# A change to a kernel

A Trainium2 kernel in raw Bass. Each change is traced through the code before it is run; then its result is given, and at the end why.

## The inputs

From the reference program:

~~~python
D_MODEL = 1024
BATCH = 1
SEQ = 2048
DEPTH = 1
PL_DIM = 256
MIX_WIDTH = D_MODEL
DIFF_WIDTH = MIX_WIDTH // 2
RWKV_WIDTH = MIX_WIDTH - DIFF_WIDTH
DIFF_HEAD_DIM = 64
DIFF_HEADS = DIFF_WIDTH // (2 * DIFF_HEAD_DIM)
RWKV_HEAD = 64
RWKV_HEADS = RWKV_WIDTH // RWKV_HEAD
D_DECAY_LORA = 64
D_AAA_LORA = 64
D_GATE_LORA = 160
IN_COLS = 3 * DIFF_WIDTH + 3 * RWKV_WIDTH
ROPE_THETA = 10000.0
Q_BLOCK = 128
NORM_EPS = 1e-6
SUBLN_EPS = 1e-5
GN_EPS = 64e-5
N_GROUPS = 4
EXPERTS_PER_GROUP = 8
N_EXPERTS = N_GROUPS * EXPERTS_PER_GROUP
TOP_K = 2
D_EXPERT = 512
MOE_BLOCK = 128
MAX_POS_OFFSET = 1024
kernel_name = "hymba_diffattn_rwkv7_hmoe_block"
~~~

The reference program's inputs, by name, type and shape:

~~~text
x: float32 [1, 2048, 1024]
p: float32 [1, 1, 2048, 256]
positions: int32 [1, 2048]
attn_norm_g: float32 [1, 1024]
w_in: float32 [1, 1024, 3072]
q_norm_g: float32 [1, 64]
k_norm_g: float32 [1, 64]
lambda_q1: float32 [1, 64]
lambda_k1: float32 [1, 64]
lambda_q2: float32 [1, 64]
lambda_k2: float32 [1, 64]
diff_out_g: float32 [1, 128]
mu_rkv: float32 [1, 3, 512]
mu_wag: float32 [1, 3, 1024]
w0: float32 [1, 512]
w_lora_a: float32 [1, 1024, 64]
w_lora_b: float32 [1, 64, 512]
a0: float32 [1, 512]
a_lora_a: float32 [1, 1024, 64]
a_lora_b: float32 [1, 64, 512]
g_lora_a: float32 [1, 1024, 160]
g_lora_b: float32 [1, 160, 512]
k_k: float32 [1, 512]
k_a: float32 [1, 512]
r_k: float32 [1, 8, 64]
gn_w: float32 [1, 512]
gn_b: float32 [1, 512]
w_out: float32 [1, 1024, 1024]
moe_norm_g: float32 [1, 1024]
w_group: float32 [1, 1024, 4]
w_expert_router: float32 [1, 4, 1024, 8]
w_gate: float32 [1, 32, 1024, 512]
w_up: float32 [1, 32, 1024, 512]
w_down: float32 [1, 32, 512, 1024]
w_pl: float32 [1, 256, 1024]
pl_norm_g: float32 [1, 1024]
pl_gate_norm_g: float32 [1, 1024]
w_pl_gate: float32 [1, 1024, 1024]
~~~

## The kernel

This version passes the check below. Parts that the changes do not touch are left out, as marked.

~~~python
import math
from contextlib import ExitStack, nullcontext
import numpy as np
import concourse.bass as bass
from concourse import mybir
F32 = mybir.dt.float32
I32 = mybir.dt.int32
BF16 = mybir.dt.bfloat16
U32 = mybir.dt.uint32
ALU = mybir.AluOpType
ACT = mybir.ActivationFunctionType
AX = mybir.AxisListType
P = 128
SEQ, D = 2048, 1024
TILES = SEQ // P
KD = D // P
QKV = 1536
RW = 512
# ... lines 19 to 21 left out
DH = 64
# ... lines 23 to 25 left out
BANK = 512
# ... lines 27 to 33 left out
def phase_project(nc, t, ident):
# ... lines 35 to 47 left out
    Z = {key: n for n, key in enumerate(order)}
    NAMES = (("zr",), ("q", "k"), ("v",), ("zk", "zv"))
    BANKS = 4
    def by_scalar(key):
        return key[0] in ("g", "q") or (key[0] == "v" and key[1] % 2 == 0)
    ACT_EV = {key: n + 1 for n, key in enumerate(k for k in order if by_scalar(k))}
    DVE_EV = {key: n + 1 for n, key in enumerate(k for k in order if not by_scalar(k))}
# ... lines 55 to 59 left out
    with ExitStack() as ctx:
        sb = lambda n, s, d=F32: ctx.enter_context(nc.sbuf_tensor(n, s, d))
# ... lines 62 to 139 left out
        def _(sp):
# ... lines 141 to 221 left out
            sp.wait_ge(ev_dve, DVE_EV[("a", TILES - 1)])
# ... lines 223 to 271 left out
        def _(act):
# ... lines 273 to 301 left out
            def evac(key):
                act.wait_ge(z_done, Z[key] + 1)
                wait_free_stage(act, key)
                n = STAGED[key]
                nc.scalar.copy(stage[n % Z_STAGES][:], pZ[:, Z[key] % BANKS, :]).then_inc(ev_act, 1)
                act.wait_ge(ev_act, ACT_EV[key])
                act.sem_inc(staged[n % Z_STAGES], 1)
            def lora_out(i):
                for name in ("w", "a"):
                    n = STAGED[(name, i)]
                    act.wait_ge(ev_dve, DVE_EV[(name, i)])
# ... lines 313 to 363 left out
            for i in range(TILES):
# ... lines 365 to 370 left out
                act.wait_ge(ev_dve, DVE_EV[("k", i)])
# ... lines 372 to 385 left out
        def _(dve):
# ... lines 387 to 405 left out
            def evac(key):
                n = STAGED[key]
                dve.wait_ge(z_done, Z[key] + 1)
                wait_free_stage(dve, key)
                bank = pZ[:, Z[key] % BANKS, :]
                if key[0] in ("w", "a"):
                    nc.vector.tensor_tensor(stage[n % Z_STAGES][:], bank, bias[:, ("w", "a").index(key[0]), :], ALU.add).then_inc(ev_dve, 1)
                else:
                    nc.vector.tensor_copy(stage[n % Z_STAGES][:], bank).then_inc(ev_dve, 1)
                    dve.wait_ge(ev_dve, DVE_EV[key])
                    dve.sem_inc(staged[n % Z_STAGES], 1)
            def evac_mixed(name, i):
                now, past = STAGED[(name, i)], STAGED[(name + "_past", i)]
                bank = pZ[:, Z[(name, i)] % BANKS, :]
# ... lines 420 to 424 left out
                nc.vector.tensor_tensor(stage[now % Z_STAGES][:], bank, stage[past % Z_STAGES][:], ALU.subtract).then_inc(ev_dve, 1)
                dve.wait_ge(ev_dve, DVE_EV[(name, i)])
# ... lines 427 to 505 left out
            def rotate(i):
# ... lines 507 to 514 left out
                half = [P, 32, h]
# ... lines 516 to 519 left out
                nc.vector.tensor_reduce(qss[:], qsq[:], AX.X, ALU.add).then_inc(qss_done, 1)
# ... lines 521 to 527 left out
                nc.vector.tensor_tensor(q3, q3, qrs[:].unsqueeze(2).broadcast_to([P, 16, DH]), ALU.mult).then_inc(rot_done, 1)
            for i in range(TILES):
                dve.wait_ge(z_done, Z[("k", i)] + 1)
                nc.vector.tensor_copy(qk[i % 2][:, BANK:D], pZ[:, Z[("k", i)] % BANKS, :]).then_inc(ev_dve, 1)
                dve.wait_ge(ev_dve, DVE_EV[("k", i)])
# ... lines 533 to 547 left out
        def _(pe):
# ... lines 549 to 555 left out
            def free_bank(key):
                n = Z[key] - BANKS
                if n >= 0:
                    if by_scalar(order[n]):
                        pe.wait_ge(ev_act, ACT_EV[order[n]])
                    else:
                        pe.wait_ge(ev_dve, DVE_EV[order[n]])
                return pZ[:, Z[key] % BANKS, :]
            def chunk(p, i, name, c):
                m = p * TILES + i
                bank = free_bank((name, i))
                for k in range(KD):
                    if i == 0 and k % KP == 0:
                        pe.wait_ge(w_low, W_ORDER.index(c) * W_PIECES + k // KP + 1)
# ... lines 570 to 658 left out
def phase_attention(nc, t, ident, ahead, spent=()):
# ... lines 660 to 681 left out
    with ExitStack() as ctx:
        sb = lambda n, s, d=F32: ctx.enter_context(nc.sbuf_tensor(n, s, d))
        sem = lambda n: t["semctx"].enter_context(nc.semaphore(n))
# ... lines 685 to 693 left out
        sums = [sb(f"prob_sums{s}", [P, 3, 2]) for s in range(2)]
# ... lines 695 to 704 left out
        consts = sem("B_consts"); half = sem("B_half"); gained = sem("B_gain"); lam_s = sem("B_lam_sum"); lam_e = sem("B_lam_exp")
# ... lines 706 to 717 left out
        def _(sp):
# ... lines 719 to 733 left out
            def load_ahead(i, n):
                name, src = (("sig", t["lo"][0]), ("a", t["lo"][1]), ("z", t["zn"]), ("rkv", t["zr"]))[n]
                sp.dma_start(ahead[name][i][:], src[i * P:(i + 1) * P, :]).then_inc(ahead["z_in"][i], 16)
            def load_params():
                for name in ("k_k", "k_a", "r_k"):
                    src = t[name].rearrange("h n -> (h n)") if name == "r_k" else t[name]
                    sp.dma_start(ahead[name][:], src.partition_broadcast(P)).then_inc(par_in, 16)
# ... lines 741 to 754 left out
        def _(pool):
# ... lines 756 to 762 left out
            def first_sums():
                z, rkv = ahead["z"][0], ahead["rkv"][0]
                pool.wait_ge(ahead["z_in"][0], 512)
                for c in (1, 0, 2):
                    cols = slice(c * RW, (c + 1) * RW)
# ... lines 768 to 786 left out
        def _(act):
# ... lines 788 to 816 left out
            def turned(n):
                for h, u in combined_beside(n):
                    copy_aT(h, u)
                    if u == 0 and h >= 1:
                        take_o(h - 1)
# ... lines 822 to 833 left out
        def _(dve):
            dve.wait_ge(consts, 1)
            nc.vector.tensor_copy(mask_h[:], mask[:])
            nc.vector.tensor_copy(ident_h[:], ident[:]).then_inc(half, 1)
# ... lines 838 to 843 left out
            nc.vector.tensor_reduce(lsum[:], lprod[:], AX.X, ALU.add).then_inc(lam_s, 1)
# ... lines 845 to 849 left out
            def maxima(n):
# ... lines 851 to 853 left out
                if c == 0:
                    nc.vector.tensor_reduce(now, scores_of(n, W[g][c]), AX.X, ALU.max, negate=True).then_inc(max_done, 1)
# ... lines 856 to 906 left out
        def _(pe):
            pe.wait_ge(half, 1)
# ... lines 909 to 971 left out
HV = 8
CK = 64
# ... lines 974 to 976 left out
class Events:
    def __init__(self, sem, names):
        self.sem, self.at = sem, {n: k + 1 for k, n in enumerate(names)}
        assert len(self.at) == len(names)
        self.n, self.seen = len(names), 0
    def value(self, name, step):
        return self.nth(self.at[name], step)
    def nth(self, k, step):
        return step * self.n + (self.n + k)
    def in_order(self, name):
        assert self.at[name] == self.seen % self.n + 1, (name, self.seen % self.n)
        self.seen += 1
# ... lines 989 to 1005 stand in the diff
QUARTER = P // 4
CHUNKS = (slice(0, CK), slice(CK, 2 * CK))
def bank_of(name):
    return MAIN_JOBS.index(name) % BANKS if name in MAIN_JOBS else BANKS + PREP_JOBS.index(name) % 2
def before_in_bank(name):
    k = PE_JOBS.index(name)
    for back, names in ((0, PE_JOBS[:k]), (1, PE_JOBS[k:])):
        same = [other for other in names if bank_of(other) == bank_of(name)]
        if same:
            return same[-1], back
def ahead_inputs(nc, ctx, top):
    sem = lambda n: ctx.enter_context(nc.semaphore(n))
    at = [top + k * KD * BANK * 4 for k in range(2)]
# ... lines 1019 to 1023 left out
def ahead_masks(nc, mixes, masks, ahead):
    right = lambda n, shape, d=F32: masks.enter_context(nc.sbuf_tensor(n, shape, d, side="right"))
    ahead["mix"] = [mixes.enter_context(nc.sbuf_tensor(f"d_mix{s}", [P, D], F32, side="right")) for s in range(2)]
# ... lines 1027 to 1032 left out
def make_masks(pool, ahead, made):
    cst, maskG, maskC, i64, ind, bits = (ahead[n] for n in ("cst", "maskG", "maskC", "i64", "ind", "bits"))
    pool.iota(bits[:, 0, :], pattern=[[0, CK]], base=0, channel_multiplier=1)
    pool.iota(bits[:, 1, :], pattern=[[1, CK]], base=0, channel_multiplier=0).then_inc(made, 1)
# ... lines 1037 to 1056 left out
def make_levels(nc, dve, ahead, made):
    bits, lv = ahead["bits"], ahead["lv"]
# ... lines 1059 to 1063 left out
    for b in range(len(LEVELS)):
# ... lines 1065 to 1069 left out
        nc.vector.tensor_tensor(lv[:, b, :], lv[:, b, :], bits[:, 1, :], ALU.mult)
        dve.drain()
def phase_rwkv(nc, t, ident, ahead):
    with ExitStack() as ctx:
        sb = lambda n, s, d=F32: ctx.enter_context(nc.sbuf_tensor(n, s, d))
        sem = lambda n: t["semctx"].enter_context(nc.semaphore(n))
        two = lambda n, s, d=F32: [sb(f"{n}{k}", s, d) for k in range(2)]
        z, rkv, sig, a = (ahead[n] for n in ("z", "rkv", "sig", "a")); g = two("c_g", [P, RW])
        k_k, k_a, r_k, kk0, cst, maskG, maskC, i64, ind, lv = (ahead[n] for n in ("k_k", "k_a", "r_k", "kk0", "cst", "maskG", "maskC", "i64", "ind", "lv"))
        gn_w = sb("c_gnw", [P, RW]); gn_b = sb("c_gnb", [P, RW])
        Pt = sb("c_P", [P, RW]); iP = sb("c_invP", [P, RW]); cumsb = sb("c_cum", [P, RW]); Pex = sb("c_Pex", [P, RW])
# ... lines 1081 to 1092 stand in the diff
        y = sb("c_y", [P, RW]); s1 = sb("c_s1", [P, HV]); s2 = sb("c_s2", [P, HV]); rsy = sb("c_rsy", [P, HV]); yo = sb("c_yo", [P, RW])
        tiny = sb("c_tiny", [P, HV])
        ps = ctx.enter_context(nc.psum_tensor("p_ring", [P, 8, BANK], F32))
        z_in = ahead["z_in"]; g_in = [sem(f"C_g_in{k}") for k in range(2)]; par = sem("C_params"); o_out = sem("C_out")
        cs_p = sem("C_zero_state"); passed = t["passed"] = sem("passed")
        PE = Events(sem("C_pe"), PE_JOBS); AC = Events(sem("C_act"), ACT_EV)
        DV = Events(sem("C_dve"), DVE_EV); PO = Events(sem("C_pool"), POOL_EV)
        block = ctx.enter_context(nc.Block())
        def bank(name):
            return ps[:, bank_of(name), :]
# ... lines 1103 to 1120 left out
        def _(sp):
            for dst, name in ((gn_w, "gn_w"), (gn_b, "gn_b")):
                sp.dma_start(dst[:], t[name].partition_broadcast(P)).then_inc(par, 16)
            def after(e, name, i):
                sp.wait_ge(e.sem, e.value(name, i))
# ... lines 1126 to 1128 left out
            def load_third(i, k, c, dst, name):
                if i >= TILES:
                    return load_w_out(i - TILES, k, c + (0 if name == "zn" else 3))
                p, cols = slice(k * QUARTER, (k + 1) * QUARTER), slice(c * RW, (c + 1) * RW)
                sp.dma_start(dst[i % 2][p, cols], t[name][i * P + k * QUARTER:i * P + (k + 1) * QUARTER, cols]).then_inc(z_in[i % 2], 16)
# ... lines 1134 to 1141 left out
            def store(i, k):
                p = slice(k * P // 2, (k + 1) * P // 2)
                sp.dma_start(t["mix"][(i - 1) * P + k * P // 2:(i - 1) * P + (k + 1) * P // 2, RW:2 * RW], yo[p, :]).then_inc(o_out, 16)
# ... lines 1145 to 1148 left out
            for i in range(TILES):
                after(PE, "pc", i - 1)
                after(PO, "ex", i - 1)
                for k, job in enumerate(("G3b", "G1b", "G2b", "Tr0")):
                    after(PE, job, i)
                    load_lora(i + 2, k, 0, sig)
                after(DV, "kp", i - 1)
                for k, job in enumerate(("X1a", "X1b", "Wa", "TX1a")):
                    after(PE, job, i)
                    load_third(i + 2, k, 1, z, "zn")
                for k, job in enumerate(("TX1b", "Wb", "Tr1", "X2a")):
# ... lines 1160 to 1177 stand in the diff
                        after(PE, job, i)
                        load_g(i, k)
                for k, job in enumerate(("X4b", "pc", "TX4a", "TX4b")):
                    after(PE, job, i)
                    load_third(i + 2, k, 2, z, "zn")
                after(PO, "bv", i - 1)
                after(DV, "bon", i - 1)
                after(AC, "vcopy", i - 1)
                for k, job in enumerate(("T0", "Tr4", "X5a", "X5b")):
                    after(PE, job, i)
                    load_third(i + 2, k, 2, rkv, "zr")
            sp.wait_ge(o_out, 32 * (TILES - 1))
            for s in range(2):
                sp.dma_start(ahead["mix"][s][:], t["mix"][s * P:(s + 1) * P, :]).then_inc(ahead["mix_in"][s], 16)
            for i in (TILES - 1, TILES):
                after(PO, "out", i)
                store(i, 0)
                store(i, 1)
            sp.wait_ge(o_out, 32 * (TILES + 1))
        @block.gpsimd
# ... lines 1198 to 1204 stand in the diff
                    if group(name) in what:
                        PO.in_order(name)
                        make().then_inc(PO.sem, 1)
                    else:
                        PO.in_order(name)
                        pool.drain().then_inc(PO.sem, 1)
                def mul(out, x0, x1, op=ALU.mult):
                    return lambda: pool.tensor_tensor(out, x0, x1, op)
                real = "prep" in what
                added = isinstance(i, int) and i < 0
                r_, k_, v_ = (slice(c * RW, (c + 1) * RW) for c in range(3))
# ... lines 1216 to 1223 left out
                if real:
                    pool.wait_ge(AC.sem, AC.value("cumsb", i))
                ev("ex", mul(cumsb[:], cumsb[:], sig[n][:], ALU.subtract))
                ev("rkv", pool.drain if added else mul(rkv[n][:, v_], rkv[n][:, v_], z[n][:, v_], ALU.add))
                pool.drain()
                ev("Rh", mul(Rh[:], rkv[n][:, r_], Pt[:]))
                if real:
                    pool.wait_ge(DV.sem, DV.value("kp", i))
                    pool.tensor_tensor(rk[:], rkv[n][:, r_], kp[:], ALU.mult)
                    pool.drain()
                ev("rk", mul(rk[:], rk[:], r_k[:]))
                if real:
# ... lines 1236 to 1249 stand in the diff
                    pool.tensor_tensor(tiny[:], s2[:], cst[:, 0, :], ALU.mult)
                    pool.drain()
                    pool.tensor_tensor(tiny[:], tiny[:], cst[:, 1, :], ALU.add)
                    pool.drain()
                ev("rsy", mul(rsy[:], tiny[:], cst[:, 2, :], ALU.pow))
                if "tail" in what:
                    pool.wait_ge(par, 16 * 2)
                    pool.wait_ge(DV.sem, DV.value("yn", i))
# ... lines 1258 to 1265 left out
                if real:
                    pool.wait_ge(DV.sem, DV.value("bon", i))
                ev("bv", lambda: pool.tensor_tensor(heads(bv[n][:]), heads(rkv[n][:, 2 * RW:3 * RW]), bon[:].unsqueeze(2).broadcast_to([P, HV, DH]), ALU.mult))
# ... lines 1269 to 1271 left out
        def _(act):
            def step(i, s, what, j):
                n = 1 - s
                def ev(name, make, *waits):
                    if group(name) in what:
                        for e, other in waits:
                            act.wait_ge(e.sem, e.value(other, i))
                        AC.in_order(name)
                        make().then_inc(AC.sem, 1)
                    else:
                        AC.in_order(name)
                        act.drain().then_inc(AC.sem, 1)
                def evac(name, out, src=None, waits=()):
                    b = bank(name)
                    ev(name, lambda: nc.scalar.copy(out, src(b) if src else b), (PE, name), *waits)
                def four(b):
                    return b.rearrange("p (h n) -> p h n", h=4)
                def narrow(b):
                    return b[:, 0:4 * CK].rearrange("p (h n) -> p h n", h=4)
                def tr(level):
                    evac(f"Tr{level}", TP[:].rearrange("p j c n -> p (j c n)"))
                def w_(f):
                    evac(f"W{f}", WU[:, half(f), :, :].rearrange("p h a d -> p h (a d)"), four)
# ... lines 1295 to 1301 stand in the diff
                w_("a")
                w_("b")
                tr(1)
                if "prep" in what:
                    act.wait_ge(PE.sem, PE.value("cum", i))
                    act.wait_ge(PO.sem, PO.value("Kh", i - 1)) if not (isinstance(i, int) and i < 0) else None
                    act.wait_ge(DV.sem, DV.value("Bh", i - 1)) if not (isinstance(i, int) and i < 0) else None
                    nc.scalar.activation(Pt[:], bank("cum"), ACT.Exp, scale=-DECAY)
                ev("P", lambda: nc.scalar.activation(iP[:], bank("cum"), ACT.Exp, scale=DECAY))
                ev("cumsb", lambda: nc.scalar.copy(cumsb[:], bank("cum")))
                x_(2, "a")
                x_(2, "b")
                ev("sqk", lambda: nc.scalar.activation(sq[:], kk0[:], ACT.Square), (PO, "kk0"))
                tr(2)
                x_(3, "a")
                x_(3, "b")
                evac("Y0", Y0[:])
                ev("Pex", lambda: nc.scalar.activation(Pex[:], cumsb[:], ACT.Exp, scale=-DECAY), (PO, "ex"))
                tr(3)
                x_(4, "a")
                x_(4, "b")
                ev("pc", lambda: nc.scalar.activation(pc[n][:], bank("pc")[:, 0:8].rearrange("p (a c) -> p a c", c=2), ACT.Exp, scale=-DECAY),
# ... lines 1324 to 1334 stand in the diff
        @block.vector
        def _(dve):
            dve.wait_ge(cs_p, 1)
            def step(i, s, what, j):
                n = 1 - s
                started = not (isinstance(i, int) and i < 0)
                def ev(name, make, *waits):
# ... lines 1342 to 1348 stand in the diff
                    else:
                        DV.in_order(name)
                        dve.drain().then_inc(DV.sem, 1)
                def fill_T(name, level, f):
                    def make():
                        src = bank(name)[:, 0:4 * CK].rearrange("p (h n) -> p h n", h=4)
# ... lines 1355 to 1360 stand in the diff
                                                             maskC[:].rearrange("p k n -> p (k n)").unsqueeze(1).broadcast_to([P, 4, P]), ALU.mult),
                       (PE, name))
                if "main" in what:
                    dve.wait_ge(PO.sem, PO.value("T_init", i - 1))
                def state(c):
                    def make():
                        nc.vector.tensor_tensor(St[:], bank(f"S{c}")[:, 0:4 * DH].rearrange("p (a d) -> p a d", d=DH), NN[:, c, :, :], ALU.add)
                        dve.drain()
                        dst = S[n][1] if c == 0 else S[s][0]
                        return nc.vector.tensor_tensor(dst[:], St[:], pc[n][:, :, c:c + 1].broadcast_to([P, 4, DH]), ALU.mult)
                    ev(f"S{c}", make, (PE, f"S{c}"))
                for f in AB:
                    fill_T(f"G3{f}", 0, f)
                for f in AB:
                    masked(f"G1{f}", AR1, f)
                for f in AB:
                    masked(f"G2{f}", AR2, f)
                for f in AB:
                    fill_T(f"TX1{f}", 1, f)
                if "prep" in what:
                    dve.wait_ge(PO.sem, PO.value("kk0", i))
                    dve.wait_ge(z_in[n], nth(i + 1, j, 1) * 512 + 512)
# ... lines 1383 to 1397 stand in the diff
                    dve.drain()
                ev("ssk", lambda: nc.vector.tensor_scalar(ssk[:], ssk[:], 1e-24, None, ALU.max))
                state(0)
# ... lines 1401 to 1409 stand in the diff
                if "tail" in what:
                    dve.wait_ge(PO.sem, PO.value("out", i - 1))
# ... lines 1412 to 1418 stand in the diff
                dve.drain()
                def mean():
                    nc.vector.tensor_reduce(s1[:], heads(y[:]), AX.X, ALU.add)
                    dve.drain()
                    return nc.vector.tensor_scalar(s1[:], s1[:], 1.0 / DH, None, ALU.mult)
# ... lines 1424 to 1432 stand in the diff
        def _(pe):
            def step(i, s, what, j):
                n = 1 - s
                first = isinstance(i, int) and i < 0
                def ready(names, waits):
                    asked = list(waits)
                    for name in names:
                        last, back = before_in_bank(name)
                        if not (back and first):
                            asked.append((*owner(last), back))
                    for e in (AC, DV, PO):
# ... lines 1444 to 1448 left out
                def skipped(name):
# ... lines 1450 to 1452 left out
                    pe.drain().then_inc(PE.sem, 1)
                    return True
                def job(name, make, *waits):
                    if not skipped(name):
                        ready((name,), waits)
                        PE.in_order(name)
                        make(bank(name)).then_inc(PE.sem, 1)
                def two_jobs(names, make, *waits):
                    if skipped(names[0]):
                        skipped(names[1])
                        return
                    ready(names, waits)
                    for n_ in range(8):
                        for k, name in enumerate(names):
                            last = make(bank(name), k, n_)
                            if n_ == 7:
                                PE.in_order(name)
                                last.then_inc(PE.sem, 1)
                def each(name, hs, mm, *waits):
                    def make(b):
                        for h in hs:
                            last = mm(b, h)
                        return last
                    job(name, make, *waits)
                def chunked(name, hs, mm, *waits):
                    def make(b):
                        for h in hs:
                            for r in CHUNKS:
                                last = mm(b[r], h, r)
                        return last
                    job(name, make, *waits)
                def cols(b, h, w):
                    return b[:, h * w:(h + 1) * w]
                def at(h):
                    return slice(DH * (h % 2), DH * (h % 2) + DH)
# ... lines 1488 to 1501 left out
                def g12(name, kind):
                    def make(b, k, n_):
                        j, r, rows = n_ // 2, CHUNKS[n_ % 2], slice(DH * k, DH * k + DH)
                        return nc.tensor.matmul(b[r, j * P:(j + 1) * P], cT[s][rows, j, kind, r], cT[s][rows, j, 0:2, r], start=True, stop=True)
                    two_jobs((name + "a", name + "b"), make)
                def tr(level):
                    def make(b):
                        for p in range(4):
                            last = nc.tensor.transpose(b[:, p * P:(p + 1) * P], T[s][:, 2 * p:2 * p + 2, :].rearrange("p h n -> p (h n)"), ident[:])
                        return last
                    job(f"Tr{level}", make, (DV, "G3b" if level == 0 else f"TX{level}b", 0))
                def x_(level, f):
                    r = CHUNKS[AB.index(f)]
                    each(f"X{level}{f}", range(HV), lambda b, h: nc.tensor.matmul(cols(b[at(h)], h // 2, CK), AR1[s][r, h, 0, :], T[s][r, h, :], start=True, stop=True),
                         (DV, "G1b" if level == 1 else f"TX{level - 1}b", 0))
                def tx(level, f):
# ... lines 1518 to 1537 stand in the diff
                    for r in CHUNKS:
                        last = nc.tensor.matmul(cols(b[r], h, DH), AR2[n][r, h, 1, :], V[n][r, h * DH:(h + 1) * DH], start=False, stop=True)
# ... lines 1540 to 1546 stand in the diff
                def d_(b, h, r):
                    return nc.tensor.matmul(cols(b, h, DH), AR2[s][r, h, 0, :], V[s][r, h * DH:(h + 1) * DH], start=True, stop=True)
                def t_(p):
                    def make(b):
                        for k, src in enumerate((AD[n][:, 0, 2 * p:2 * p + 2, :].rearrange("p h d -> p (h d)"), Rh[:, p * P:(p + 1) * P], Bh[n][:, p * P:(p + 1) * P], Kh[n][:, p * P:(p + 1) * P])):
                            last = nc.tensor.transpose(b[:, k * P:(k + 1) * P], src, ident[:])
                        return last
                    job(f"T{p}", make, (DV, "Ah", 0), (PO, "Kh", 0))
                each("G3a", hs_of("a"), g3, (AC, "T3", 1))
                each("G3b", hs_of("b"), g3)
                g12("G1", 2)
                def level(l):
                    tr(l - 1); x_(l, "a"); x_(l, "b")
                def filled(l):
# ... lines 1561 to 1572 stand in the diff
            for i in range(1, TILES - 1):
                step(i, i % 2, {"main", "tail", "prep"}, None)
            step(TILES - 1, 1, {"main", "tail"}, None)
            step(TILES, 0, {"tail"}, None)
def half(f):
    return slice(AB.index(f), HV, 2)
def hs_of(f):
    return range(AB.index(f), HV, 2)
# ... lines 1581 to 1635 left out
def phase_out(nc, t, ident, logits, emb, ahead):
    with ExitStack() as ctx:
        sb = lambda n, s, d=F32: ctx.enter_context(nc.sbuf_tensor(n, s, d))
        sem = lambda n: t["semctx"].enter_context(nc.semaphore(n))
# ... lines 1640 to 1656 left out
        def _(sp):
# ... lines 1658 to 1669 left out
            def step(i, s):
# ... lines 1671 to 1674 left out
                sp.dma_start(t["y"][bass.ds(i * 2 * P + BLOCKS // 2 * P, 2 * P), :].rearrange("(b p) n -> p b n", p=P),
                             zeros[:].unsqueeze(1).broadcast_to([P, 2, D])).then_inc(z_out, 16)
# ... lines 1677 to 1702 left out
        def _(act):
# ... lines 1704 to 1709 left out
            for n in range(4):
                half, ks = slice(n // 2 * BANK, (n // 2 + 1) * BANK), slice(n % 2 * 4, n % 2 * 4 + 4)
                act.wait_ge(s_w[n // 2], 32 * 16)
                split_high(nc, w2[0][:, ks, half], w_sb[n // 2][:, ks, :]).then_inc(w_high, 1)
# ... lines 1714 to 1731 left out
        def _(dve):
# ... lines 1733 to 1739 left out
            def copy_logits(i):
                dve.wait_ge(lg_psum, i + 1)
                nc.vector.tensor_copy(logits[:, bass.ds(i, 1), :], p_l[:, 0:GROUPS + EXPERTS].unsqueeze(1)).then_inc(lg_sb, 1)
            for n in range(4):
                half, ks = slice(n // 2 * BANK, (n // 2 + 1) * BANK), slice(n % 2 * 4, n % 2 * 4 + 4)
                dve.wait_ge(w_high, n + 1)
                split_low(nc, w2[1][:, ks, half], w_sb[n // 2][:, ks, :], w2[0][:, ks, half]).then_inc(w_low, 1)
                if n == 0:
                    copy_mT(0, 0)
            def step(i, s):
# ... lines 1750 to 1756 left out
                for h in range(2):
                    dve.wait_ge(out_done, i * 2 + (h + 1))
                    half = slice(h * BANK, (h + 1) * BANK)
                    nc.vector.tensor_tensor(x1[s][:, half], p_o[:, h, :], x[s][:, half], ALU.add).then_inc(x1_half[h], 1)
# ... lines 1761 to 1831 left out
def phase_route(nc, t, logits, wts, dest, ids, tab, ends, order, wgu, wd, gu_in, up_in, dn_in, emb, ident, rows_of):
    with ExitStack() as ctx:
        sb = lambda n, s, d=F32: ctx.enter_context(nc.sbuf_tensor(n, s, d))
        sem = lambda n: t["semctx"].enter_context(nc.semaphore(n))
# ... lines 1836 to 1843 left out
        before = sb("r_before", [P, P]); ones = sb("r_ones", [P, P])
# ... lines 1845 to 1896 left out
        def _(act):
            def turned(i):
                s = i % 2
                act.wait_ge(emb["pe"], PL_TURNED[i])
                if i >= 2:
                    act.wait_ge(emb["pe"], PL_DONE[i - 2])
                split_high(nc, pT[s][0][:].rearrange("p k n -> p (k n)"), p_pT[:, s, :])
                if i >= 2:
                    act.wait_ge(emb["low"], i)
                nc.scalar.copy(pT_raw[s], p_pT[:, s, :]).then_inc(emb["act"], 1)
# ... lines 1907 to 1972 left out
        def _(dve):
# ... lines 1974 to 1988 left out
            tt(gex[:], logits[:, :, 0:GROUPS], gmax[:, :, 0:1].broadcast_to(s4), ALU.subtract).then_inc(s_gm, 1)
# ... lines 1990 to 2009 left out
            tt(diff[:].unsqueeze(2), emax[:, :, 1:2], emax[:, :, 0:1], ALU.subtract).then_inc(s_d, 1)
# ... lines 2011 to 2072 left out
            v.tensor_scalar(cols[:, 2:3], cols[:, 2:3], last_turn[:, 0:1], None, ALU.min).then_inc(s_cols, 1)
# ... lines 2074 to 2125 left out
def phase_experts(nc, t, ident, ids, tab, ends, order, wgu, wd, gu_in, up_in, dn_in, w_plg, fin, emb, rows_of, y_out):
    with ExitStack() as ctx:
        sb = lambda n, s, d=F32: ctx.enter_context(nc.sbuf_tensor(n, s, d))
        sem = lambda n: t["semctx"].enter_context(nc.semaphore(n))
# ... lines 2130 to 2145 left out
        def _(sp):
# ... lines 2147 to 2170 left out
            for half in range(2):
                sp.dma_start(w_plg[:, half], t["w_pl_gate"][:, half * BANK:(half + 1) * BANK].rearrange("(k p) n -> p k n", p=P)).then_inc(s_plg, 16)
# ... lines 2173 to 2332 left out
        def _(pe):
# ... lines 2334 to 2347 left out
            def gate_up(i):
# ... lines 2349 to 2351 left out
                for g in range(8):
# ... lines 2353 to 2355 left out
                    bank = (p_g, p_u)[g // 4]
# ... lines 2357 to 2383 left out
    sb = lambda n, s: t["semctx"].enter_context(nc.sbuf_tensor(n, s, F32))
    sem = lambda n: t["semctx"].enter_context(nc.semaphore(n))
# ... lines 2386 to 2391 left out
def phase_final(nc, t, ident, wq, wq_at, wts, dest, fin, emb, ends, y_out):
    with ExitStack() as ctx:
        sb = lambda n, s, d=F32: ctx.enter_context(nc.sbuf_tensor(n, s, d))
        sem = lambda n: t["semctx"].enter_context(nc.semaphore(n))
# ... lines 2396 to 2486 left out
        def _(act):
# ... lines 2488 to 2507 left out
            def turned(i):
                act.wait_ge(emb["pe"], PL_TURNED[i])
                if i >= EARLY + 2:
                    act.wait_ge(emb["pe"], PL_DONE[i - 2])
                split_high(nc, pT[i % 2][0][:].rearrange("p k n -> p (k n)"), p_pT[:, i % 2, 0:PL]).then_inc(emb["act"], 1)
# ... lines 2513 to 2665 left out
        sb = lambda n, s, d=F32: ctx.enter_context(nc.sbuf_tensor(n, s, d))
# ... lines 2667 to 2733 left out
~~~

## The check

Each version is built for the chip and then run in the instruction-level simulator with its race detector on. The run must end, and the outputs must be finite and agree with the reference within bounds. A version can fail by a data race, a semaphore race, a deadlock, NaN or inf, wrong values, a read of memory that it has not written, or a refusal by the build. The simulator fills memory that was never written with NaN and refuses most reads of bytes that still belong to an earlier tile.

## Change 1, to the kernel above

~~~diff
--- before.py
+++ after.py
@@ -989,17 +989,17 @@
 AB = "ab"
 PE_JOBS = ["cum", "G3a", "G3b", "G1a", "G1b", "G2a", "G2b",
            "Tr0", "X1a", "X1b", "Wa", "TX1a", "TX1b", "Wb",
-           "Tr1", "X2a", "X2b", "MN0", "MN1", "TX2a", "TX2b",
-           "Tr2", "X3a", "X3b", "S0", "RT0", "RT1", "TX3a", "TX3b", "Y0", "S1", "Ya", "Yb",
+           "Tr1", "X2a", "X2b", "MR0", "MR1", "NN0", "NN1", "TX2a", "TX2b",
+           "Tr2", "X3a", "X3b", "S0", "TX3a", "TX3b", "Y0", "S1", "Ya", "Yb",
            "Tr3", "X4a", "X4b", "pc", "TX4a", "TX4b", "T0",
-           "Tr4", "X5a", "X5b", "T1", "D", "TX5a", "TX5b", "T2", "T3", "Tr5"]
+           "Tr4", "X5a", "X5b", "T1", "D", "TX5a", "TX5b", "T2", "T3"]
 PREP_JOBS = ("cum", "pc", "T0", "T1", "T2", "T3")
-TAIL = ("Wa", "Wb", "MN0", "MN1", "RT0", "RT1", "Y0", "S0", "S1", "Ya", "Yb", "sqy", "s1", "yc", "s2", "yn", "ysum", "rsy", "out")
+TAIL = ("Wa", "Wb", "MR0", "MR1", "NN0", "NN1", "Y0", "S0", "S1", "Ya", "Yb", "sqy", "s1", "yc", "s2", "yn", "ysum", "rsy", "out")
 PREP = PREP_JOBS + ("P", "cumsb", "Pex", "sqk", "vcopy", "kp", "ssk", "kkn", "Ah", "Bh", "bon", "T_init", "rkv", "kk0", "rsk", "ex", "b", "Kh", "Rh", "rk", "bv")
 ACT_EV = ["Tr0", "X1a", "X1b", "Wa", "Wb", "Tr1", "P", "cumsb", "X2a", "X2b", "sqk", "Tr2", "X3a", "X3b", "Y0", "Pex",
-          "Tr3", "X4a", "X4b", "pc", "Tr4", "sqy", "X5a", "X5b", "T0", "T1", "T2", "T3", "Tr5", "vcopy", "D"]
-DVE_EV = ["G3a", "G3b", "G1a", "G1b", "G2a", "G2b", "TX1a", "TX1b", "kp", "TX2a", "TX2b", "MN0", "MN1", "ssk", "S0", "TX3a", "TX3b",
-          "bon", "RT0", "RT1", "kkn", "S1", "Ya", "Yb", "Bh", "Ah", "TX4a", "TX4b", "s1", "yc", "s2", "TX5a", "TX5b", "yn"]
+          "Tr3", "X4a", "X4b", "pc", "Tr4", "sqy", "T0", "T1", "TX5a", "TX5b", "T2", "T3", "vcopy", "D"]
+DVE_EV = ["G3a", "G3b", "G1a", "G1b", "G2a", "G2b", "TX1a", "TX1b", "kp", "MR0", "MR1", "TX2a", "TX2b", "NN0", "NN1", "ssk", "S0", "TX3a", "TX3b",
+          "bon", "kkn", "S1", "Ya", "Yb", "Bh", "Ah", "TX4a", "TX4b", "s1", "yc", "X5a", "X5b", "s2", "yn"]
 POOL_EV = ["kk0", "ex", "rkv", "Rh", "rk", "rsk", "T_init", "b", "Kh", "rsy", "bv", "out"]
 MAIN_JOBS = [n for n in PE_JOBS if n not in PREP_JOBS]
 BANKS = 6
@@ -1081,12 +1081,12 @@
         sq = sb("c_sq", [P, RW]); kp = sb("c_kp", [P, RW]); kkn = sb("c_kkn", [P, RW]); bb = sb("c_b", [P, RW])
         rk = sb("c_rkp", [P, RW]); bon = sb("c_bon", [P, HV]); ssk = sb("c_ssk", [P, HV]); rsk = sb("c_rsk", [P, HV])
         AD = two("c_AD", [P, 2, HV, DH])
-        Bh = two("c_Bh", [P, RW]); Kh = two("c_Kh", [P, RW]); Rh = sb("c_Rh", [P, RW]); V = two("c_V", [P, RW]); bv = two("c_bv", [P, RW])
+        BA = two("c_BA", [P, 3 * HV, DH]); Kh = two("c_Kh", [P, RW]); Rh = sb("c_Rh", [P, RW]); V = two("c_V", [P, RW]); bv = two("c_bv", [P, RW])
         cT = two("c_cT", [P, 4, 4, P])
         pc = two("c_pc", [P, 4, 2])
-        AR1 = two("c_AR1", [P, HV, 2, CK]); AR2 = two("c_AR2", [P, HV, 2, CK])
+        Bh = [b[:, 0:HV, :].rearrange("p h d -> p (h d)") for b in BA]; AR1 = [b[:, HV:3 * HV, :].rearrange("p (h k) n -> p h k n", k=2) for b in BA]; AR2 = two("c_AR2", [P, HV, 2, CK])
         T = two("c_T", [P, HV, CK])
-        TT = two("c_TT", [P, HV, CK]); TP = sb("c_TP", [P, 4, 2, CK]); X = sb("c_X", [P, 2, 4, CK])
+        TT = two("c_TT", [P, HV, CK]); TP = sb("c_TP", [P, 4, 2, CK]); X = sb("c_X", [P, 2, 4, CK]); IX = sb("c_one_plus_X", [P, 2, 4, CK])
         WU = sb("c_WU", [P, HV, 2, DH]); RpT = sb("c_RpT", [P, 4, P]); Y0 = sb("c_Y0", [P, RW])
         MT = sb("c_MT", [P, 2, 4, DH]); NN = sb("c_NN", [P, 2, 4, DH]); St = sb("c_Stmp", [P, 4, DH])
         S = [two(f"c_S{k}", [P, 4, DH]) for k in range(2)]
@@ -1160,18 +1160,18 @@
                     after(PE, job, i)
                     load_third(i + 2, k, 1, rkv, "zr")
                 after(PO, "Kh", i - 1)
-                for k, job in enumerate(("X2b", "MN1", "TX2a", "TX2b")):
+                for k, job in enumerate(("X2b", "MR1", "NN1", "TX2b")):
                     after(PE, job, i)
                     load_lora(i + 2, k, 1, a)
                 for k, job in enumerate(("Tr2", "X3a", "X3b", "S0")):
                     after(PE, job, i)
                     load_third(i + 2, k, 0, z, "zn")
-                for k, job in enumerate(("RT1", "TX3a", "TX3b", "Y0")):
+                for k, job in enumerate(("TX3a", "TX3b", "Y0", "S1")):
                     after(PE, job, i)
                     load_third(i + 2, k, 0, rkv, "zr")
                 if i >= 2:
                     after(PO, "out", i - 1)
-                    for k, job in enumerate(("S1", "Yb")):
+                    for k, job in enumerate(("Ya", "Yb")):
                         after(PE, job, i)
                         store(i - 1, k)
                     for k, job in enumerate(("Tr3", "X4a")):
@@ -1198,7 +1198,9 @@
         def _(pool):
             for k in range(2):
                 pool.memset(S[k][0][:], 0.0)
-            pool.tensor_copy(tiny[:], cst[:, 0, :]).then_inc(cs_p, 1)
+            pool.tensor_copy(IX[:].rearrange("p c h n -> p (c h) n"), i64[:].unsqueeze(1).broadcast_to([P, HV, CK]))
+            pool.tensor_copy(tiny[:], cst[:, 0, :])
+            pool.drain().then_inc(cs_p, 1)
             def step(i, s, what, j):
                 n = 1 - s
                 def ev(name, make):
@@ -1236,14 +1238,14 @@
                     pool.wait_ge(DV.sem, DV.value("ssk", i))
                 ev("rsk", mul(rsk[:], ssk[:], cst[:, 2, :], ALU.pow))
                 if real:
-                    pool.wait_ge(PE.sem, PE.value("Tr5", i - 1)) if not (isinstance(i, int) and i < 0) else None
+                    pool.wait_ge(PE.sem, PE.value("X5b", i - 1)) if not (isinstance(i, int) and i < 0) else None
                     pool.sem_inc(passed, 1)
                 ev("T_init", lambda: pool.tensor_copy(T[n][:], i64[:].unsqueeze(1).broadcast_to([P, HV, CK])))
                 if real:
                     pool.wait_ge(DV.sem, DV.value("kkn", i))
                 ev("b", mul(bb[:], kkn[:], a[n][:]))
                 if real:
-                    pool.wait_ge(PE.sem, PE.value("MN1", i))
+                    pool.wait_ge(PE.sem, PE.value("NN1", i))
                 ev("Kh", mul(Kh[n][:], kp[:], iP[:]))
                 if "tail" in what:
                     pool.wait_ge(DV.sem, DV.value("s2", i))
@@ -1295,7 +1297,9 @@
                 def x_(level, f):
                     evac(f"X{level}{f}", X[:, AB.index(f), :, :], narrow)
                 def t_(p):
-                    evac(f"T{p}", cT[n][:, p, :, :], lambda b: b.rearrange("p (k n) -> p k n", k=4), ((DV, "RT1"),))
+                    evac(f"T{p}", cT[n][:, p, :, :], lambda b: b.rearrange("p (k n) -> p k n", k=4), ((DV, "MR1"),))
+                def turned(f):
+                    evac(f"TX5{f}", TT[s][:, half(f), :], narrow)
                 tr(0)
                 x_(1, "a")
                 x_(1, "b")
@@ -1324,11 +1328,12 @@
                    (PE, "pc"), (DV, "S1"))
                 tr(4)
                 ev("sqy", lambda: nc.scalar.activation(sq[:], y[:], ACT.Square), (DV, "yc"))
-                x_(5, "a")
-                x_(5, "b")
-                for p in range(4):
-                    t_(p)
-                evac("Tr5", TT[s][:], lambda b: b.rearrange("p (h n) -> p h n", h=HV))
+                t_(0)
+                t_(1)
+                turned("a")
+                turned("b")
+                t_(2)
+                t_(3)
                 ev("vcopy", lambda: nc.scalar.copy(V[n][:], rkv[n][:, 2 * RW:3 * RW]), (PO, "rkv"), (PE, "Y0"))
                 evac("D", AD[s][:, 1, :, :], heads)
             steps(act, step)
@@ -1342,7 +1347,7 @@
                     if group(name) in what:
                         for e, other in waits:
                             dve.wait_ge(e.sem, e.value(other, i))
-                        if name[:2] in ("G3", "TX"):
+                        if name[:2] in ("G3", "TX", "X5"):
                             dve.sem_inc(passed, 1)
                         DV.in_order(name)
                         make().then_inc(DV.sem, 1)
@@ -1355,6 +1360,12 @@
                         m = lv[:, level, :].unsqueeze(1).broadcast_to([P, 4, CK])
                         return nc.vector.copy_predicated(T[s][:, half(f), :], m, src)
                     ev(name, make, (PE, name))
+                def add_to_one(f):
+                    def make():
+                        src = bank(f"X5{f}")[:, 0:4 * CK].rearrange("p (h n) -> p h n", h=4)
+                        m = lv[:, 5, :].unsqueeze(1).broadcast_to([P, 4, CK])
+                        return nc.vector.copy_predicated(IX[:, AB.index(f), :, :], m, src)
+                    ev(f"X5{f}", make, (PE, f"X5{f}"))
                 def masked(name, dst, f):
                     ev(name, lambda: nc.vector.tensor_tensor(dst[s][:, half(f), :, :].rearrange("p h k n -> p h (k n)"),
                                                              bank(name).rearrange("p (h n) -> p h n", h=4),
@@ -1383,15 +1394,16 @@
                     nc.vector.scalar_tensor_tensor(kp[:], a[n][:], -1.0, k_a[:], ALU.add, ALU.mult)
                     dve.drain()
                 ev("kp", lambda: nc.vector.scalar_tensor_tensor(kp[:], kp[:], 1.0, rkv[n][:, RW:2 * RW], ALU.add, ALU.mult))
+                for c, r in enumerate(CHUNKS):
+                    def mr():
+                        b = bank(f"MR{c}").rearrange("p (a k d) -> p a k d", k=2, d=DH)
+                        nc.vector.tensor_tensor(MT[:, c, :, :], b[:, :, 0, :], i64[:].unsqueeze(1).broadcast_to([P, 4, DH]), ALU.add)
+                        return nc.vector.tensor_tensor(RpT[:, :, r], b[:, :, 1, :], cT[n][:, :, 1, r], ALU.add)
+                    ev(f"MR{c}", mr, (PE, f"MR{c}"))
                 for f in AB:
                     fill_T(f"TX2{f}", 2, f)
                 for c in range(2):
-                    def mn():
-                        b = bank(f"MN{c}")
-                        nc.vector.tensor_tensor(MT[:, c, :, :], b[:, 0:4 * DH].rearrange("p (a d) -> p a d", d=DH),
-                                                i64[:].unsqueeze(1).broadcast_to([P, 4, DH]), ALU.add)
-                        return nc.vector.tensor_copy(NN[:, c, :, :], b[:, 4 * DH:8 * DH].rearrange("p (a d) -> p a d", d=DH))
-                    ev(f"MN{c}", mn, (PE, f"MN{c}"))
+                    ev(f"NN{c}", lambda: nc.vector.tensor_copy(NN[:, c, :, :], bank(f"NN{c}")[:, 0:4 * DH].rearrange("p (a d) -> p a d", d=DH)), (PE, f"NN{c}"))
                 if "prep" in what:
                     dve.wait_ge(AC.sem, AC.value("sqk", i))
                     nc.vector.tensor_reduce(ssk[:], heads(sq[:]), AX.X, ALU.add)
@@ -1401,9 +1413,6 @@
                 for f in AB:
                     fill_T(f"TX3{f}", 3, f)
                 ev("bon", lambda: nc.vector.tensor_reduce(bon[:], heads(rk[:]), AX.X, ALU.add), (PO, "rk"))
-                for c, r in enumerate(CHUNKS):
-                    ev(f"RT{c}", lambda: nc.vector.tensor_tensor(RpT[:, :, r], bank(f"RT{c}")[:, 0:4 * CK].rearrange("p (a n) -> p a n", a=4),
-                                                                 cT[n][:, :, 1, r], ALU.add), (PE, f"RT{c}"))
                 ev("kkn", lambda: nc.vector.tensor_tensor(heads(kkn[:]), heads(kk0[:]), rsk[:].unsqueeze(2).broadcast_to([P, HV, DH]), ALU.mult),
                    (PO, "rsk"))
                 state(1)
@@ -1412,7 +1421,7 @@
                 for f in AB:
                     ev(f"Y{f}", lambda: nc.vector.tensor_tensor(heads(y[:])[:, half(f), :], bank(f"Y{f}")[:, 0:4 * DH].rearrange("p (h n) -> p h n", h=4),
                                                                 heads(Y0[:])[:, half(f), :], ALU.add), (PE, f"Y{f}"), (AC, "Y0"))
-                ev("Bh", lambda: nc.vector.tensor_tensor(Bh[n][:], bb[:], iP[:], ALU.mult), (PO, "b"), (PE, "MN1"))
+                ev("Bh", lambda: nc.vector.tensor_tensor(Bh[n][:], bb[:], iP[:], ALU.mult), (PO, "b"), (PE, "NN1"))
                 ev("Ah", lambda: nc.vector.scalar_tensor_tensor(AD[n][:, 0, :, :], heads(kkn[:]), -1.0, heads(Pex[:]), ALU.mult, ALU.mult), (AC, "Pex"), (PE, "Wb"))
                 for f in AB:
                     fill_T(f"TX4{f}", 4, f)
@@ -1424,9 +1433,9 @@
                 ev("s1", mean)
                 dve.drain()
                 ev("yc", lambda: nc.vector.tensor_tensor(heads(y[:]), heads(y[:]), s1[:].unsqueeze(2).broadcast_to([P, HV, DH]), ALU.subtract))
+                for f in AB:
+                    add_to_one(f)
                 ev("s2", lambda: nc.vector.tensor_reduce(s2[:], heads(sq[:]), AX.X, ALU.add), (AC, "sqy"))
-                for f in AB:
-                    fill_T(f"TX5{f}", 5, f)
                 ev("yn", lambda: nc.vector.tensor_tensor(heads(y[:]), heads(y[:]), rsy[:].unsqueeze(2).broadcast_to([P, HV, DH]), ALU.mult), (PO, "rsy"))
             steps(dve, step)
         @block.tensor
@@ -1518,20 +1527,20 @@
                     def make(b):
                         for h in hs_of(f):
                             for c, r in enumerate(CHUNKS):
-                                last = nc.tensor.matmul(cols(b[r], h // 2, CK), TP[at(h), h // 2, c, :], X[at(h), c, h // 2, :], start=True, stop=True)
+                                pair = (TP[at(h), h // 2, c, :], X[at(h), c, h // 2, :]) if level < 5 else (IX[at(h), c, h // 2, :], TP[at(h), h // 2, c, :])
+                                last = nc.tensor.matmul(cols(b[r], h // 2, CK), *pair, start=True, stop=True)
                         return last
-                    job(f"TX{level}{f}", make, (AC, f"X{level}b", 0), (AC, f"Tr{level - 1}", 0))
+                    job(f"TX{level}{f}", make, (AC if level < 5 else DV, f"X{level}b", 0), (AC, f"Tr{level - 1}", 0))
                 def w_(f):
                     chunked(f"W{f}", hs_of(f), lambda b, h, r: nc.tensor.matmul(cols(b, h // 2, P), TT[n][r, h, :], AD[n][r, :, h, :], start=True, stop=True),
                             (AC, "D", 1))
-                def mn(b, c, h):
-                    r, o, col, hc = CHUNKS[c], at(h), (h // 2) * DH, slice(h * DH, h * DH + DH)
-                    nc.tensor.matmul(b[o, col:col + DH], WU[r, h, 0, :], Bh[n][r, hc], start=True, stop=True)
-                    nc.tensor.matmul(b[o, 4 * DH + col:4 * DH + col + DH], Bh[n][r, hc], WU[r, h, 1, :], start=True, stop=False)
-                    return nc.tensor.matmul(b[o, 4 * DH + col:4 * DH + col + DH], Kh[n][r, hc], V[n][r, hc], start=False, stop=True)
-                def rt(b, c, h):
-                    r = CHUNKS[c]
-                    return nc.tensor.matmul(b[at(h), (h // 2) * CK:(h // 2 + 1) * CK], WU[r, h, 0, :], AR1[n][r, h, 1, :], start=True, stop=True)
+                def mr(b, c, h):
+                    r, col = CHUNKS[c], (h // 2) * 2 * DH
+                    return nc.tensor.matmul(b[at(h), col:col + 2 * DH], WU[r, h, 0, :], BA[n][r, h:2 * h + 10:h + 9, :], start=True, stop=True)
+                def nn(b, c, h):
+                    r, out, hc = CHUNKS[c], b[at(h), (h // 2) * DH:(h // 2 + 1) * DH], slice(h * DH, h * DH + DH)
+                    nc.tensor.matmul(out, Bh[n][r, hc], WU[r, h, 1, :], start=True, stop=False)
+                    return nc.tensor.matmul(out, Kh[n][r, hc], V[n][r, hc], start=False, stop=True)
                 def y0(b, h):
                     for r in CHUNKS:
                         nc.tensor.matmul(cols(b[r], h, DH), AR1[n][r, h, 1, :], WU[r, h, 1, :], start=True, stop=False)
@@ -1540,7 +1549,7 @@
                     return last
                 def s_(c):
                     each(f"S{c}", range(HV), lambda b, h: nc.tensor.matmul(b[at(h), (h // 2) * DH:(h // 2 + 1) * DH], MT[at(h), c, h // 2, :], S[n][c][at(h), h // 2, :], start=True, stop=True),
-                         (DV, f"MN{c}", 0), *(((DV, "S0", 0),) if c else ((DV, "S1", 1),)))
+                         (DV, f"NN{c}", 0), *(((DV, "S0", 0),) if c else ((DV, "S1", 1),)))
                 def y_(b, k, n_):
                     j, c, rows = n_ // 2, n_ % 2, slice(DH * k, DH * k + DH)
                     return nc.tensor.matmul(cols(b[CHUNKS[c]], j, DH), RpT[rows, j, CHUNKS[c]], S[n][c][rows, j, :], start=True, stop=True)
@@ -1561,12 +1570,11 @@
                     tx(l, "a"); tx(l, "b")
                 g12("G2", 3)
                 level(1); w_("a"); filled(1); w_("b")
-                level(2); two_jobs(("MN0", "MN1"), mn, (AC, "Wb", 0)); filled(2)
-                level(3); s_(0); two_jobs(("RT0", "RT1"), rt); filled(3)
-                each("Y0", range(HV), y0); s_(1); two_jobs(("Ya", "Yb"), y_, (DV, "RT1", 0), (DV, "S0", 0))
+                level(2); two_jobs(("MR0", "MR1"), mr, (AC, "Wb", 0)); two_jobs(("NN0", "NN1"), nn); filled(2)
+                level(3); s_(0); filled(3)
+                each("Y0", range(HV), y0); s_(1); two_jobs(("Ya", "Yb"), y_, (DV, "MR1", 0), (DV, "S0", 0))
                 level(4); job("pc", chunk_ends); filled(4); t_(0)
                 level(5); t_(1); chunked("D", range(HV), d_, (DV, "G2b", 0), (AC, "vcopy", 1)); filled(5); t_(2); t_(3)
-                chunked("Tr5", range(HV), lambda b, h, r: nc.tensor.matmul(cols(b, h, CK), T[s][r, h, :], i64[r, :], start=True, stop=True), (DV, "TX5b", 0))
             step(-1, 1, {"prep"}, None)
             pe.wait_ge(cs_p, 1)
             step(0, 0, {"main", "prep"}, None)
~~~

### Trace

1. The diff, hunk by hunk.
 - Job and event lists: `MN0/1`, `RT0/1` and `Tr5` go, and `MR0/1`, `NN0/1` come. `X5a/b` becomes a DVE event and `TX5a/b` an ACT event. `MAIN_JOBS`, which sets banks mod 6, changes.
 - Buffers: `Bh` and `AR1` become views of `BA` ([P, 24, 64]). `IX` ([P, 2, 4, 64], 2 KiB per partition) is new.
 - SP: the PE events that pace the loads and stores are renamed or moved.
 - Pool: it fills `IX` with identities and a drain now raises `cs_p`. `T_init` waits for `X5b`, and `Kh` for `NN1`.
 - ACT: `turned` evacuates `TX5` into `TT`, and `t_` waits for `MR1`.
 - DVE: `add_to_one`, `mr` and the `NN` copy are new. `RT` and the level-5 `fill_T` go.
 - PE: `tx` swaps operands at level 5, and `mr` and `nn` are new.

2. `in_order` demands that list order equals code order.
 - PE emits G3, G1, G2, Tr0, X1, Wa, TX1, Wb, Tr1, X2, MR0, MR1, NN0, NN1, TX2, Tr2, X3, S0, TX3, Y0, S1, Ya, Yb, Tr3, X4, pc, TX4, T0, Tr4, X5, T1, D, TX5, T2, T3, as listed. The place of `cum` is not printed.
 - ACT ends tr(4), sqy, T0, T1, TX5a, TX5b, T2, T3, vcopy, D, as listed.
 - DVE runs TX1, kp, MR, TX2, NN, ssk, S0, TX3, bon, kkn, S1, Y, Bh, Ah, TX4, s1, yc, X5, s2, yn, as listed.

3. Banks, by index mod 6: G3a..G2b 0-5, Tr0 0, X1 1-2, Wa 3, TX1 4-5, Wb 0, Tr1 1, X2 2-3, MR 4-5, NN 0-1, TX2 2-3, Tr2 4, X3 5 and 0, S0 1, TX3 2-3, Y0 4, S1 5, Ya 0, Yb 1, Tr3 2, X4 3-4, TX4 5 and 0, Tr4 1, X5 2-3, D 4, TX5 5 and 0. That makes 43 jobs. The wrap gives G3a after TX5b with `back` 1, which `before_in_bank` returns. The two members of each `two_jobs` lie in different banks.

4. Can these bank waits form a cycle?
 - X3b needs DVE NN0, and DVE reaches it after TX2, which PE issues before X3.
 - Tr4 needs DVE Yb, earlier in DVE than TX4. X5a and X5b need ACT Tr3 and X4a.
 - TX5 needs DVE `X5b`. DVE reaches that through TX4, s1 and yc, none of which waits for ACT's T0 or T1. ACT passes `sqy` once yc is done.
 - T2 and T3 reuse the banks of T0 and T1, which ACT empties before it waits for TX5.
 No cycle appears in the printed waits. `owner` is left out; each new name occurs in just one of ACT's and DVE's lists.

5. Is the level-5 algebra the same?
 - Formerly T received the masked T·X, and Tr5 transposed it. After level 4, T is block diagonal with 32×32 blocks, so masked(T·X) equals T·masked(X).
 - `IX` holds 1 + masked(X). With `IX[at(h), c, h//2, :]` stationary and `TP[at(h), h//2, c, :]` moving, the product `lhsT.T @ rhs` is (1 + mX)ᵀTᵀ, the transpose of the new T.
 - Output goes to `cols(b[r], h // 2, CK)`, and `turned` puts it in `TT[s][:, half(f), :]`, so heads and chunks match `TT[n][r, h, :]` in `w_`.
 - Rows of `IX` sit at `at(h)` rather than at chunk rows. The mask already served T's chunk 1 on partitions 64-127 as well as chunk 0, so `lv[:, 5, :]` has to repeat every 64 partitions. Its building lines are not printed.

6. Who writes `IX` before its first use? Pool copies `i64` into [P, 8, 64], and `pool.drain().then_inc(cs_p, 1)` follows; DVE starts with `dve.wait_ge(cs_p, 1)`. Positions outside the mask stay identity for ever, and each step rewrites the same masked ones. X5a of step 1 writes after PE's X5a of step 1, whose semaphore value lies above TX5b of step 0. The Trainium skill's TensorE page says matmuls complete in program order, so the old read is over.

7. Was Tr5's wait protecting T? `T_init` at step i writes T[n], used in step i-1. Its last readers there are now Tr4, X5a and X5b; TX5 reads `IX` and `TP`, and Tr5 is gone. The new wait on `X5b` of i-1 covers them, and X5 itself waited for DVE TX4b, so the last write of T is covered too. At i=0 the value comes from PE's drained events.

8. In the printed lines `passed` gets 2 (G3) + 8 (TX1-4) + 2 (X5) from DVE per main step, 12 as before, plus Pool's one. The wait for `X5b` no longer orders Pool's increment behind DVE's two X5 increments, but the wait for DVE's `ssk` still does. Any waiter on `passed` is in left-out lines.

9. `mr` reads `BA[n][r, h:2*h+10:h+9, :]`. For h=0 it takes indices 0 and 9, for h=3 it takes 3 and 15, for h=7 it takes 7 and 23 of 24. AR1 of head h with k=1 is 8+2h+1 = 2h+9, so the pair is Bh and AR1 as wanted. The count is always 2, and the output of 128 columns at (h//2)*128 fills 512 fp32, one bank. DVE splits it as (a k d) = 4·2·64 into `MT` and `RpT`, with one PSUM input per instruction.

10. Are rows within one bank from different row tiles? MR and NN use `r = CHUNKS[c]`, fixed per bank. TX5 uses `at(h)` with h all even or all odd, also fixed. So the skill's PSUM warning about row tiles does not apply. `nn` opens and closes each accumulation group in one call, so a later `start=True` in the bank clears nothing still open.

11. Overwrites around the moved work. `RpT` is written earlier in the step, but PE's MR of step i follows Yb of i-1. `cT[n]` is read by MR and rewritten by ACT behind `(DV, "MR1")`. `Bh` and `Kh` are rewritten behind `NN1`, which follows MR. S reads `MT` behind `NN{c}`, later than MR1 on the same semaphore. Ya waits for MR1 and S0. `TT` reaches W behind ACT's D of the step before, which follows TX5b.

12. SP's new pacing jobs are in PE order. The waits that guard data (`pc`, `ex`, `Kh`, `kp`, `bv`, `bon`, `vcopy`, `out`) stay where they were. The 2 KiB of `IX` cannot be set against a total, since many allocations are left out.

13. Nothing printed fails. The riskiest new access is Pool's rewrite of T after `X5b`, closed by `pool.wait_ge(PE.sem, PE.value("X5b", i - 1))` together with TX5's change of operands. The remaining doubt lies in hidden users of `passed`, the hidden mask lines and space. The forecast is that the version will pass.

Verdict before the run: it passes the check (chance of passing: 84 in 100).

### Result

The version passed the check. It also gave the right result on a Trainium2 chip.

## Why change 1 passed

A near version failed with a data race:

~~~text
PsumBankConflict: PSUM bank conflict (core 0): PE WRITE(p_ring) and the earlier PE WRITE(p_ring) both use PSUM bank 0, partitions 0-31, and nothing orders them: the earlier instruction is PE instruction #5033 and engine PE is only synchronized with PE instructions through #4995. PSUM collision: two Tensor Engine matmuls from different row tiles (stationary operands at SBUF partitions 0 and 64, tiling mode 64x64) write the same PSUM bank quadrant (partitions 0-63 and 0-63) without ordering. The PE array runs different row tiles of one tiling mode concurrently; on trn2 this is NRT error 1004 (PSUM_COLLISION) at 4 or more fp32 columns per matmul and silently wrong sums at 1-2 columns.
[cut]
~~~

From that version to this one (the hunks that bear on the fault; 5 others are left out):

~~~diff
--- before.py
+++ after.py
@@ -990,14 +990,14 @@
 PE_JOBS = ["cum", "G3a", "G3b", "G1a", "G1b", "G2a", "G2b",
            "Tr0", "X1a", "X1b", "Wa", "TX1a", "TX1b", "Wb",
-           "Tr1", "X2a", "X2b", "MR0", "MR1", "NN", "TX2a", "TX2b",
+           "Tr1", "X2a", "X2b", "MR0", "MR1", "NN0", "NN1", "TX2a", "TX2b",
            "Tr2", "X3a", "X3b", "S0", "TX3a", "TX3b", "Y0", "S1", "Ya", "Yb",
            "Tr3", "X4a", "X4b", "pc", "TX4a", "TX4b", "T0",
            "Tr4", "X5a", "X5b", "T1", "D", "TX5a", "TX5b", "T2", "T3"]
 PREP_JOBS = ("cum", "pc", "T0", "T1", "T2", "T3")
-TAIL = ("Wa", "Wb", "MR0", "MR1", "NN", "Y0", "S0", "S1", "Ya", "Yb", "sqy", "s1", "yc", "s2", "yn", "ysum", "rsy", "out")
+TAIL = ("Wa", "Wb", "MR0", "MR1", "NN0", "NN1", "Y0", "S0", "S1", "Ya", "Yb", "sqy", "s1", "yc", "s2", "yn", "ysum", "rsy", "out")
 PREP = PREP_JOBS + ("P", "cumsb", "Pex", "sqk", "vcopy", "kp", "ssk", "kkn", "Ah", "Bh", "bon", "T_init", "rkv", "kk0", "rsk", "ex", "b", "Kh", "Rh", "rk", "bv")
 ACT_EV = ["Tr0", "X1a", "X1b", "Wa", "Wb", "Tr1", "P", "cumsb", "X2a", "X2b", "sqk", "Tr2", "X3a", "X3b", "Y0", "Pex",
           "Tr3", "X4a", "X4b", "pc", "Tr4", "sqy", "T0", "T1", "TX5a", "TX5b", "T2", "T3", "vcopy", "D"]
-DVE_EV = ["G3a", "G3b", "G1a", "G1b", "G2a", "G2b", "TX1a", "TX1b", "kp", "MR0", "MR1", "TX2a", "TX2b", "NN", "ssk", "S0", "TX3a", "TX3b",
+DVE_EV = ["G3a", "G3b", "G1a", "G1b", "G2a", "G2b", "TX1a", "TX1b", "kp", "MR0", "MR1", "TX2a", "TX2b", "NN0", "NN1", "ssk", "S0", "TX3a", "TX3b",
           "bon", "kkn", "S1", "Ya", "Yb", "Bh", "Ah", "TX4a", "TX4b", "s1", "yc", "X5a", "X5b", "s2", "yn"]
 POOL_EV = ["kk0", "ex", "rkv", "Rh", "rk", "rsk", "T_init", "b", "Kh", "rsy", "bv", "out"]
@@ -1537,11 +1538,8 @@
                     r, col = CHUNKS[c], (h // 2) * 2 * DH
                     return nc.tensor.matmul(b[at(h), col:col + 2 * DH], WU[r, h, 0, :], BA[n][r, h:2 * h + 10:h + 9, :], start=True, stop=True)
-                def nn(b):
-                    for h in range(HV):
-                        for c, r in enumerate(CHUNKS):
-                            out, hc = b[at(h), (c * 4 + h // 2) * DH:(c * 4 + h // 2 + 1) * DH], slice(h * DH, h * DH + DH)
-                            nc.tensor.matmul(out, Bh[n][r, hc], WU[r, h, 1, :], start=True, stop=False)
-                            last = nc.tensor.matmul(out, Kh[n][r, hc], V[n][r, hc], start=False, stop=True)
-                    return last
+                def nn(b, c, h):
+                    r, out, hc = CHUNKS[c], b[at(h), (h // 2) * DH:(h // 2 + 1) * DH], slice(h * DH, h * DH + DH)
+                    nc.tensor.matmul(out, Bh[n][r, hc], WU[r, h, 1, :], start=True, stop=False)
+                    return nc.tensor.matmul(out, Kh[n][r, hc], V[n][r, hc], start=False, stop=True)
                 def y0(b, h):
                     for r in CHUNKS:
@@ -1573,5 +1571,5 @@
                 g12("G2", 3)
                 level(1); w_("a"); filled(1); w_("b")
-                level(2); two_jobs(("MR0", "MR1"), mr, (AC, "Wb", 0)); job("NN", nn); filled(2)
+                level(2); two_jobs(("MR0", "MR1"), mr, (AC, "Wb", 0)); two_jobs(("NN0", "NN1"), nn); filled(2)
                 level(3); s_(0); filled(3)
                 each("Y0", range(HV), y0); s_(1); two_jobs(("Ya", "Yb"), y_, (DV, "MR1", 0), (DV, "S0", 0))
~~~

The place most easily broken was `nn`. Each head makes one sum for each of two chunks, whose operands start at SBUF partitions 0 and 64, and both sums go to `b[at(h), ...]`.

In the near version `job("NN", nn)` wrote both chunks into one bank, in different columns. For `h = 0`, `c = 0` and then `c = 1` use row tiles 0 and 64 on output partitions 0-63. `NN` is entry 18 of `MAIN_JOBS` counted from 0, so bank 0. The message names bank 0, operands at partitions 0 and 64, and partitions 0-63 twice, so its unnamed pair is likely inside `NN`.

Here `r = CHUNKS[c]` goes with job `NN{c}`: `NN0` (bank 0) holds only row tile 0, `NN1` (bank 1) only row tile 64. `two_jobs` alternates them in different banks. `MR0` and `MR1` do the same, and each `TX5` bank has one parity of `h`.

The rule is in the message and the PSUM skill page: different row tiles of one tiling mode may not write one bank and quadrant at once, and queue order does not separate them. The error code matches the page, at 64 columns per matmul. The version passed the check and was right on a chip; the near version is shown only with its simulator message.

The trace in hindsight. Step 10 decided it: MR and NN are "fixed per bank", which for NN is exactly what the near version lacked; its `mr` was already the same. The recount agrees: 43 main jobs, MR in banks 4-5, NN in 0-1, TX5 in 5 and 0, 12 DVE increments of `passed`.

Steps 5, 8 and 12 rested on left-out lines: the level mask, any waiters on `passed`, and the space total. Step 5's 32×32 blocks also depend on the unprinted mask lines. The pass settles all of these for this run. Step 13 ranked the rewrite of `T` above the row tiles, though the near version failed on the row tiles.

To carry over. When matmuls of one job are regrouped into PSUM banks, list for each bank the start partition of the stationary operand and the output quadrants: two row tiles of one tiling mode that share a bank and quadrant need a wait or an explicit drain between them, or separate banks or output quadrants.
